# A change to a kernel

A Trainium2 kernel in raw Bass. Each change is traced through the code before it is run; then its result is given, and at the end why.

## The inputs

From the reference program:

~~~python
D_MODEL = 1024
BATCH = 1
SEQ = 512
DEPTH = 1
CHUNK = 64
Q_BLOCK = 128
ROPE_THETA = 500000.0
EPS = 1e-6
NEG = -1e30
MLA_HEADS = 8
MLA_Q_LORA = 384
MLA_KV_LORA = 256
MLA_NOPE = 64
MLA_ROPE = 32
MLA_V = 64
DSA_HEADS = 8
DSA_HEAD_DIM = 64
DSA_ROT = DSA_HEAD_DIM // 4
IDX_HEADS = 8
IDX_DIM = 64
IDX_ROT = IDX_DIM // 4
DSA_TOPK_MAX = 256
N_GROUPS = 8
EXPERTS_PER_GROUP = 4
N_EXPERTS = N_GROUPS * EXPERTS_PER_GROUP
EXPERT_FF = 256
TOPK_IN_GROUP = 2
IN_SIZES = (
    MLA_Q_LORA,
    MLA_KV_LORA,
    MLA_ROPE,
    DSA_HEADS * DSA_HEAD_DIM,
    DSA_HEADS * DSA_HEAD_DIM,
    DSA_HEADS * DSA_HEAD_DIM,
    IDX_HEADS * IDX_DIM,
    IDX_DIM,
    IDX_HEADS,
    D_MODEL,
    D_MODEL,
)
IN_WIDTH = sum(IN_SIZES)
MEM_LEN = 256
HEAD_DIM = 64
SB_HEADS = 8
SB_WIDTH = SB_HEADS * HEAD_DIM
DIL_CONFIG = ((128, 1), (512, 4), (2048, 16))
N_DIL_GROUPS = 3
DIL_HEADS_PER_GROUP = 4
DIL_HEADS = N_DIL_GROUPS * DIL_HEADS_PER_GROUP
DIL_WIDTH = DIL_HEADS * HEAD_DIM
def setup_inputs(seed=0):
    out = dict(first_inputs(seed))
    for name, value in second_inputs(seed + 1).items():
        if name != "x":
            out[name + "_2"] = value
    return out
def setup_inputs(seed=0):
    import zlib
    import numpy as np
    out = dict(_drawn_inputs(seed))
    spreads = {}
    factors = {'mla_q_norm_g': 4.127,
     'mla_kv_norm_g': 3.608,
     'b_router_group': 4.617,
     'b_router_expert': 5.729,
     'g_mix_2': 5.387,
     'g_mem_2': 8.0,
     'g_q_dil_2': 8.0,
     'g_k_dil_2': 8.0,
     'g_q_mem_2': 8.0,
     'g_k_mem_2': 8.0,
     'b_gate_2': 8.0,
     'g_ffn_2': 41.086}
    for name, (base, spread) in spreads.items():
        noise = np.random.default_rng([zlib.crc32(name.encode()), seed]).standard_normal(out[name].shape)
        drawn = base * np.exp(spread * noise) if base else spread * noise
        out[name] = __import__('jax').numpy.asarray(drawn.astype(out[name].dtype))
    for name, factor in factors.items():
        out[name] = (out[name] * factor).astype(out[name].dtype)
    return out
~~~

## The kernel

This version passes the check below. Parts that the changes do not touch are left out, as marked.

~~~python
from contextlib import ExitStack
import numpy as np
import concourse.bass as bass
from concourse import mybir
F32 = mybir.dt.float32
F32R = mybir.dt.float32r
U32 = mybir.dt.uint32
I32 = mybir.dt.int32
ALU = mybir.AluOpType
ACT = mybir.ActivationFunctionType
AX = mybir.AxisListType
EPS = 1e-6
NEG = -1e30
CONST = {}
# ... lines 15 to 18 left out
    CONST[_name] = (_at, _w)
    _at += _w
NCONST = -(-_at // 8) * 8
GAIN = {}
# ... lines 23 to 25 left out
    GAIN[_name] = (_at, _w)
    _at += _w
NGAIN = -(-_at // 8) * 8
def constants():
    f = np.float32
    c = np.zeros((128, NCONST), f)
    def put(name, a):
        o, w = CONST[name]
        c[:a.shape[0], o:o + w] = a.reshape(a.shape[0], w)
# ... lines 35 to 71 left out
def lay(i):
# ... lines 73 to 78 left out
    cq, ckv, kr, qb, kb, vb, qi, ki, wi, ga, gb = np.split(
# ... lines 80 to 114 left out
    consts, bd = constants()
    def put(name, a, rows):
        o, w = GAIN[name]
        g[:, o:o + w] = np.broadcast_to(a[None, :], (128, w)) if rows else a.reshape(w, 128).T
# ... lines 119 to 122 left out
    for name, key in (("qd", "g_q_dil_2"), ("kd", "g_k_dil_2"), ("qm", "g_q_mem_2"), ("km", "g_k_mem_2")):
        put(name, np.tile(i[key][0], 128 // i[key][0].size), False)
# ... lines 125 to 133 left out
        self.sem, self.value, self.base = sem, base, base
    def __call__(self, count):
        return self.sem, self.base + count
    def up(self, by):
        self.value += by
        return self.sem, by
class Own:
    def __init__(self, sem):
        self.sem, self.n = sem, 0
# ... lines 143 to 146 left out
def r(a):
    return a.bitcast(F32R)
def span(k, w=128):
    return slice(w * k, w * k + w)
def program(nc, d, out, sizes):
    ctx = ExitStack()
    with ctx:
        def sb(name, shape, c, dt=F32):
            t = c.enter_context(nc.sbuf_tensor(name, shape, dt))
            return t[(slice(None),) * len(shape)]
# ... lines 157 to 163 left out
        def sem(name, new=False):
            if new or not spare:
                s = Signal(ctx.enter_context(nc.semaphore(name)), 0)
            else:
                s = spare.pop(0)
            if not new:
                taken.append(s)
            return s
# ... lines 172 to 174 left out
        def sems(names, new=False):
            return [sem(n, new) for n in names.split()]
        bank = [ctx.enter_context(nc.psum_tensor(f"bank{k}", [128, 512], F32))[:, :] for k in range(8)]
        C = sb("C", [128, NCONST], ctx)
        X, XC = sb2("X", [128, 4, 1024], ctx)
        HTh = XC.rearrange("p b (k n) -> p (b k) n", k=2)
        G = sb("G", [128, NGAIN], ctx)
        cc = lambda n: C[:, CONST[n][0]:CONST[n][0] + CONST[n][1]]
        gg = lambda n: G[:, GAIN[n][0]:GAIN[n][0] + GAIN[n][1]]
        ident = cc("ident")
        vs, as_ = Own(sem("dve_step").sem), Own(sem("act_step").sem)
        in_x, in_c, in_g = sems("in_x in_c in_g")
        n_sq, n_var, n_root, n_rows, n_turn, n_keptA, n_keptV = sems("n_sq n_var n_root n_rows n_turn n_keptA n_keptV")
        cw = ctx.enter_context(ExitStack())
        HT, HTl = sb2("HT", [128, 8, 512], cw)
        NS = 3
        w_at = nc.sbuf_base
        W2 = [sb2(f"W{k}", [128, 4096], cw) for k in range(NS)]
        w_in = [sem(f"w_in{k}") for k in range(NS)]
        taken.clear()
        offs = np.concatenate([[0], np.cumsum(np.array(sizes) * 128)])
        loaded = [0]
        FREE = {}
        def w_src(n):
            return d["weights"][int(offs[n]):int(offs[n + 1])].rearrange("(p f) -> p f", p=128)
        def load_weights(e, upto):
            for n in range(loaded[0], upto):
                if n >= NS:
                    e.wait_ge(*FREE[n - NS])
                e.dma_start(W2[n % NS][0][:, 0:sizes[n]], w_src(n)).then_inc(*w_in[n % NS].up(16))
            loaded[0] = max(loaded[0], upto)
# ... lines 206 to 219 left out
        def dve_newton(e, o, v, t, inverse=False):
            if not inverse:
                k = vs(e.reciprocal(o, o))
                e.wait_ge(vs.sem, k)
            k = vs(e.tensor_tensor(t, o, o, ALU.mult))
            e.wait_ge(vs.sem, k)
            k = vs(e.tensor_tensor(t, t, v, ALU.mult))
            e.wait_ge(vs.sem, k)
            k = vs(e.tensor_scalar(t, t, -0.5, 1.5, ALU.mult, ALU.add))
            e.wait_ge(vs.sem, k)
            k = vs(e.tensor_tensor(o, o, t, ALU.mult))
            e.wait_ge(vs.sem, k)
# ... lines 232 to 234 left out
        class Norm:
# ... lines 236 to 239 left out
            def act_sums(self, e):
                for b in range(4):
                    e.activation(self.xn[:, b, 0:1024], X[:, b, :], ACT.Square, accum_out=self.ss[:, b:b + 1]).then_inc(*n_sq.up(1))
            def act_root(self, e):
                e.wait_ge(*n_var(self.use + 1))
                e.activation(self.o, self.v, ACT.Sqrt).then_inc(*n_root.up(1))
# ... lines 246 to 248 left out
            def dve_rows(self, e):
                self.dve_scale(e)
                for b in range(4):
                    e.tensor_scalar(self.xn[:, b, 0:1024], X[:, b, :], self.o[:, b:b + 1], None, ALU.mult).then_inc(*n_rows.up(1))
            def pe_turn(self, e):
                for k in range(8):
                    for b in range(4):
                        if k == 0:
                            e.wait_ge(*n_rows(4 * self.turn + b + 1))
                        i = e.transpose(bank[k][:, span(b)], self.xn[:, b, span(k)], ident)
                    i.then_inc(*n_turn.up(1))
            def act_keep(self, e):
                for k in range(0, 8, 2):
                    e.wait_ge(*n_turn(8 * self.turn + k + 1))
                    e.activation(self.dst[:, k, :], bank[k], ACT.Copy, scale=self.gain[:, k:k + 1]).then_inc(*n_keptA.up(1))
            def dve_keep(self, e):
                for k in range(1, 8, 2):
# ... lines 266 to 273 stand in the diff
            def __getitem__(self, at):
                return self.tiles[at[1]][at[0], at[2]]
        ht = lambda k, tb: HT[:, k, span(tb)]
# ... lines 277 to 288 left out
        class Attention:
# ... lines 290 to 380 left out
            def act(self, e, step):
# ... lines 382 to 388 left out
                if 0 <= n < self.n and n % 2 == 0:
                    i, h = self.unit(n)
                    e.wait_ge(*self.turned(n + 1))
# ... lines 392 to 396 left out
                if 0 <= n < self.n:
# ... lines 398 to 401 left out
                    if not self.bias and n >= len(self.P):
                        e.wait_ge(*self.turned(n - len(self.P) + 1))
                    e.activation(p, p if self.bias else self.banks[0][:, 0:kn], ACT.Exp, bias=self.NM[:, n:n + 1],
                                 scale=-1.0 if self.bias else self.scale, accum_out=self.RS[:, n:n + 1]).then_inc(*self.powered.up(1))
            def store(self, e, i, bk):
                kk = self.heads * self.width // 128
                e.activation(self.oT[:, :, span(self.rows(i))], bk[:, 0:128 * kk].rearrange("p (k t) -> p k t", k=kk), ACT.Copy).then_inc(*self.stored.up(1))
            def steps(self):
                return self.n + self.pause * (self.n // self.heads - 1) + 7
        with ExitStack() as c0:
            oTa, oTal = sb2("oTa", [128, 4, 512], c0)
            oTb, oTbl = sb2("oTb", [128, 4, 512], c0)
# ... lines 414 to 451 stand in the diff
                BI = sb("BI", [128, 4, 512], c1)
# ... lines 453 to 459 left out
                c2 = c1.enter_context(ExitStack())
# ... lines 461 to 463 left out
                SU = [sb(f"SU{n}", [128, 768], c2) for n in range(4)]
                wiN = sb("wiN", [128, 4, 8], c2)
                t1, t2 = sb("t1", [128, 128], c2), sb("t2", [128, 128], c2)
                ss, rt, va_, tm = (sb(n, [128, 8], c2) for n in ("ssc", "rtc", "vac", "tmc"))
                M8 = sb("M8", [128, 8], c2)
                r_prod, r_out, r_sq, r_var, r_root, r_work, r_turn, r_keep = sems("r_prod r_out r_sq r_var r_root r_work r_turn r_keep")
# ... lines 470 to 475 stand in the diff
                NORMED = {0: 384, 5: 256}
# ... lines 477 to 481 left out
                def quarter(t, j):
                    c = slice(2 * j * WIDTH[t], (2 * j + 2) * WIDTH[t])
# ... lines 484 to 490 stand in the diff
                    e.activation(r(hi), raw, ACT.Copy).then_inc(*q_hi.up(1))
                def dve_quarter(e, t, j):
                    raw, hi, lo = quarter(t, j)
                    e.wait_ge(*q_hi(4 * t + j + 1))
                    e.tensor_tensor(r(lo), raw, hi, ALU.subtract).then_inc(*q_lo.up(1))
# ... lines 496 to 515 left out
                def dve_index(e, j):
# ... lines 517 to 539 left out
                    if part == 15:
                        vs(e.tensor_scalar(BI[:, i, 0:kn], WA[:, 0:kn], -1.5e30, NEG, ALU.is_gt, ALU.mult))
                for t in range(10):
                    FREE[t] = r_prod(4 * t + 4)
# ... lines 544 to 552 stand in the diff
                                t, tb = divmod(n, 4)
                                if tb == 0:
# ... lines 555 to 560 stand in the diff
                                bk = bank[n % 2][:, 0:nw]
# ... lines 562 to 567 stand in the diff
                                        e.matmul(bk, r(HTl[:, k, a]), r(hi[:, c]), start=k == 0, stop=False)
                                        e.matmul(bk, r(HTh[:, k, a]), r(lo[:, c]), start=False, stop=False)
                                        i = e.matmul(bk, r(HTh[:, k, a]), r(hi[:, c]), start=False, stop=k == 7)
# ... lines 571 to 576 left out
                            if n in at:
# ... lines 578 to 586 left out
                                for g in range(2 if t == 8 else 1):
# ... lines 588 to 592 left out
                                    for j, x in enumerate(srcs):
                                        i = e.transpose(bk[0:p, span(j)], x, ident)
                                i.then_inc(*r_turn.up(1))
                            for u in index_units(step):
                                pe_logits(e, u)
                        e.wait_ge(*i_sum(24))
# ... lines 599 to 606 stand in the diff
                                t, tb = divmod(n, 4)
                                e.wait_ge(*r_prod(n + 1))
# ... lines 609 to 611 left out
                                else:
# ... lines 613 to 620 left out
                                    if t in NORMED:
# ... lines 622 to 625 left out
                                        e.activation(sq[:, 0:NORMED[t]], s[:, 0:NORMED[t]], ACT.Square, accum_out=ss[:, c:c + 1]).then_inc(*r_sq.up(1))
                            n = step - 4
                            if n in at:
# ... lines 629 to 645 left out
                                else:
                                    e.activation({1: qiT, 2: qbT, 3: kbT}[t][:, :, span(tb)], by(b0, 4), ACT.Copy).then_inc(*r_keep.up(1))
                            n = step - 2
                            if 0 <= n < 40 and n // 4 in NORMED:
# ... lines 650 to 652 left out
                                e.activation(rt[:, c:c + 1], va_[:, c:c + 1], ACT.Sqrt).then_inc(*r_root.up(1))
# ... lines 654 to 656 left out
                            if step in (34, 35):
                                e.wait_ge(*FREE[7])
                                e.wait_ge(*r_keep(at[11] + 1))
                                e.activation(qbO[64:128, p, :], qbT[64:128, p, :], ACT.Copy).then_inc(*b_odd.up(1))
                            if step in (36, 37):
                                e.wait_ge(*b_odd(step - 35))
                                e.activation(qbT[64:128, p, :], zero[64:128], ACT.Copy)
                            if step in (38, 39):
                                e.activation(qbO[0:64, p, :], zero[0:64], ACT.Copy)
                            for u in index_units(step):
# ... lines 667 to 674 stand in the diff
                                t, tb = divmod(n, 4)
# ... lines 676 to 678 left out
                                dve_newton(e, o, va_[:, c:c + 1], tm[:, c:c + 1])
# ... lines 680 to 682 left out
                            if n in at:
# ... lines 684 to 694 left out
                                if t in NORMED:
                                    c = tb if t == 0 else 4 + tb
                                    e.wait_ge(*r_sq(c + 1))
                                    e.tensor_scalar(va_[:, c:c + 1], ss[:, c:c + 1], 1.0 / NORMED[t], EPS, ALU.mult, ALU.add).then_inc(*r_var.up(1))
# ... lines 699 to 724 left out
                    def _(e):
                        e.wait_ge(*att_b.scored(32))
                        load_weights(e, 13)
                    @block.tensor
                    def _(e):
                        for step in range(att_b.steps()):
                            att_b.pe(e, step)
                            if step < 5:
                                warm(e, 1, 3)
                            att_a.pe(e, step)
                    @block.vector
                    def _(e):
                        for step in range(att_b.steps()):
                            att_b.dve(e, step)
                            att_a.dve(e, step)
                    @block.scalar
                    def _(e):
                        for step in range(att_b.steps() + 1):
                            att_b.act(e, step)
                            att_a.act(e, step)
            release()
            OUT_BANK = (0, 4, 1, 5, 2, 6, 3, 7)
            class Gates:
# ... lines 748 to 878 left out
                def dve(self, e):
# ... lines 880 to 884 left out
                    for m in range(8):
# ... lines 886 to 901 left out
                        e.tensor_tensor(r(self.YL[:, m, :]), g[0], self.YH[:, m, :], ALU.subtract).then_inc(*self.y_lo.up(1))
                    e.wait_ge(*in_x(self.x_in))
                    for u in range(8):
                        e.wait_ge(*self.x_mm(u + 1))
                        o = X[:, u % 4, span(u // 4, 512)]
                        e.tensor_tensor(o, o, bank[OUT_BANK[u]], ALU.add).then_inc(*self.x_add.up(1))
            with ExitStack() as c1:
# ... lines 909 to 915 stand in the diff
                        e.memset(ZR, 0.0).then_inc(*zeros.up(1))
                    @block.sync
                    def _(e):
                        load_weights(e, 15)
                        e.wait_ge(*zeros(1))
                        for j in range(11):
                            e.dma_start(d["hs"][span(j), :].rearrange("p (r c) -> p r c", r=4),
                                        ZR.unsqueeze(1).to_broadcast([128, 4, 257])).then_inc(*hs_zero.up(16))
                        load_weights(e, 20)
                        e.wait_ge(*g1.gated(16))
                        e.dma_start(X, d["x"].rearrange("(b p) n -> p b n", p=128)).then_inc(*in_x.up(16))
                        load_weights(e, 21)
                        e.wait_ge(*hs_zero(176))
# ... lines 929 to 947 left out
        with ExitStack() as c0:
            second_at = nc.sbuf_base
            XN = sb("XN", [128, 4, 1028], c0)
# ... lines 951 to 1011 left out
            MT = nc.alloc_sbuf_tensor_at("MT", [128, 8, 256], F32, offset=229376 - 8192 - 64)[:, :, :]
# ... lines 1013 to 1019 stand in the diff
                fr_in = sem("fr_in")
# ... lines 1021 to 1026 left out
                RK, RG, SF = sb("RK", [128, 8, 8], c1), sb("RG", [128, 4, 8], c1), sb("SF", [128, 4], c1)
# ... lines 1028 to 1031 left out
                e_logit, e_off, e_exp, e_off2, e_exp2, e_count, e_group, e_slot = sems("e_logit e_off e_exp e_off2 e_exp2 e_count e_group e_slot")
# ... lines 1033 to 1035 left out
                with nc.Block() as block:
                    @block.sync
                    def _(e):
                        e.dma_start(FR, d["frow"]).then_inc(*fr_in.up(16))
                        e.dma_start(ME, d["mem"].rearrange("(b p) n -> p b n", p=128)).then_inc(*me_in.up(16))
                        load_weights(e, 21)
                        load_up(e, 0)
                        e.dma_start(WKV[0], w_src(MK)).then_inc(*kv_in[0].up(16))
                        load_up(e, 1)
                        load_dn(e, 0)
                        load_dn(e, 1)
                        load_dn(e, 2)
                        e.wait_ge(*e_logit(1))
                        load_up(e, 2)
                        e.wait_ge(*scattered(64))
                        for t in (0, 1, NT):
                            load_rows(e, t)
# ... lines 1053 to 1076 left out
                    def _(e):
                        norm.act_sums(e)
                        norm.act_root(e)
                        e.wait_ge(*me_in(16))
                        for b in range(2):
                            if b:
                                e.wait_ge(*k_sq(1))
                            e.activation(msq, ME[:, b, :], ACT.Square, accum_out=sm[:, b:b + 1]).then_inc(*k_sq.up(1))
# ... lines 1085 to 1091 stand in the diff
                        e.activation(EX, EX, ACT.Exp).then_inc(*e_exp.up(1))
                        for k in range(8):
# ... lines 1094 to 1103 left out
                    def _(e):
# ... lines 1105 to 1108 left out
                        for b in range(4):
                            e.scalar_tensor_tensor(XN[:, b, 0:1024], X[:, b, :], norm.o[:, b:b + 1], FR, ALU.mult, ALU.mult).then_inc(*n_rows.up(1))
                        e.wait_ge(*k_sq(2))
                        e.tensor_scalar(vm, sm, 1.0 / 1024, EPS, ALU.mult, ALU.add).then_inc(*k_var.up(1))
                        vs(e.tensor_scalar(G8, cc("iota")[:, 0:8], 128.0, None, ALU.mult))
# ... lines 1114 to 1120 stand in the diff
                        for b in range(2):
                            e.tensor_scalar(ME[:, b, :], ME[:, b, :], rm[:, b:b + 1], None, ALU.mult).then_inc(*k_rows.up(1))
                        dve_up(e, 0)
                        e.wait_ge(*e_logit(1))
                        then(e.tensor_tensor(LG, bank[0][:, 0:160].rearrange("p (t n) -> p t n", t=4),
                                             gg("br").unsqueeze(1).to_broadcast([128, 4, 40]), ALU.add))
# ... lines 1127 to 1129 left out
                        e.tensor_tensor(EX, LG[:, :, 0:8], g8[:, :, 0:1].to_broadcast([128, 4, 8]), ALU.subtract).then_inc(*e_off.up(1))
# ... lines 1131 to 1199 left out
                        then(e.tensor_tensor(IF, cc("rows").unsqueeze(1).to_broadcast([128, NO, 4]), col(GI).to_broadcast([128, NO, 4]), ALU.add))
                        e.tensor_copy(IX, IF.rearrange("p a b -> p (a b)")).then_inc(*e_slot.up(1))
                    @block.gpsimd
                    def _(e):
                        e.wait_ge(vs.sem, gates_in[0])
                        e.wait_ge(*e_slot(1))
                        for tb in range(4):
                            e.indirect_dma_start(HS[:, :], bass.IndirectOffsetOnAxis(ap=SL_[:, tb:tb + 1], axis=0), XN[:, tb, :], None).then_inc(*scattered.up(16))
# ... lines 1208 to 1212 left out
            yg_in = sems("yg_in0 yg_in1 yg_in2 yg_in3", True)
# ... lines 1214 to 1229 left out
            def dve_build(e, t, part):
# ... lines 1231 to 1233 left out
                e.tensor_tensor(r(HXl[place(t) - 1][:, s, :]), bank[3].rearrange("p (a b) -> p a b", a=4), HXh[place(t) - 1][:, s, :], ALU.subtract).then_inc(*m_hxl.up(1))
            out_at = second_at + 57408
# ... lines 1236 to 1242 stand in the diff
            WM, WMr = (nc.alloc_sbuf_tensor_at(n, [128, 4096], F32, offset=second_at)[:, :] for n in ("WM", "WMr"))
            WVH = nc.alloc_sbuf_tensor_at("WVH", [128, 4096], F32, offset=out_at + 24576)[:, :]
            SECOND = [(W2[0][0], UP[1][1], W2[0][1]), (W2[1][0], UP[0][1], W2[1][1]), (W2[2][0], WVH, W2[2][1]), (WM, UP[1][1], WMr)]
# ... lines 1246 to 1249 left out
            def load_job(e, t):
                if t >= 26:
                    e.wait_ge(*j_mm(4 * (t - 26) + 4))
                e.dma_start(JW[t % 2][0][:, 0:sizes[t]], w_src(t)).then_inc(*w_in[t % NS].up(16))
# ... lines 1254 to 1260 left out
            def dve_job(e, t, part):
                c = span(part, sizes[t] // 2)
                e.wait_ge(*jw_hi(2 * (t - 24) + part + 1))
                e.tensor_tensor(r(JW[t % 2][2][:, c]), JW[t % 2][0][:, c], JW[t % 2][1][:, c], ALU.subtract).then_inc(*jw_lo.up(1))
# ... lines 1265 to 1338 left out
            def dve_second(e, g):
                raw, hi, lo = SECOND[g]
                for n in range(2):
                    e.wait_ge(*qw_hi(2 * g + n + 1))
                    e.tensor_tensor(r(lo[:, span(n, 2048)]), raw[:, span(n, 2048)], hi[:, span(n, 2048)], ALU.subtract).then_inc(*qw_lo.up(1))
            def act_two_norms(e):
# ... lines 1345 to 1347 left out
                for tb in range(4):
                    e.wait_ge(*m_add(tb + 1))
                    e.activation(DN[tb // 2][0][:, span(tb % 2, 1024)], X[:, tb, :], ACT.Square, accum_out=SQ[:, tb:tb + 1]).then_inc(*f_sq.up(1))
                    e.wait_ge(*f_gain(tb + 1))
                    e.activation(rows2[:, tb, :], XN[:, tb, 0:1024], ACT.Square, accum_out=SQ[:, 4 + tb:5 + tb]).then_inc(*f_sq.up(1))
                e.wait_ge(*f_var(1))
# ... lines 1354 to 1363 stand in the diff
            def dve_two_norms(e):
                e.wait_ge(*f_sq(8))
                k = vs(e.tensor_scalar(VA[:, 0:4], SQ[:, 0:4], 1.0 / 1024, EPS, ALU.mult, ALU.add))
                e.wait_ge(vs.sem, k)
                k = vs(e.tensor_scalar(TM[:, 0:4], VA[:, 0:4], EPS, None, ALU.mult))
# ... lines 1369 to 1372 left out
                for b in range(4):
                    e.tensor_scalar(rows2[:, b, :], XN[:, b, 0:1024], RT[:, 4 + b:5 + b], None, ALU.mult).then_inc(*n_rows.up(1))
                for k in range(8):
                    e.wait_ge(*h2_hi(k + 1))
                    e.scalar_tensor_tensor(r(HTl[:, k, :]), bank[k], norm2.gain[:, k:k + 1], HTh[:, k, :], ALU.mult, ALU.subtract).then_inc(*h2_lo.up(1))
# ... lines 1378 to 1419 left out
            with nc.Block() as block:
# ... lines 1421 to 1542 left out
                def _(e):
# ... lines 1544 to 1575 left out
                    for u in range(0, 16, 2):
# ... lines 1577 to 1582 left out
                        dst, scale = second_out(u)
                        e.activation(dst, bank[u % 8], ACT.Copy, scale=scale).then_inc(*q_keptA.up(1))
                @block.vector
                def _(e):
# ... lines 1587 to 1615 left out
                    for u in range(1, 16, 2):
# ... lines 1617 to 1622 left out
                        dst, scale = second_out(u)
                        e.tensor_scalar(dst, bank[u % 8], scale, None, ALU.mult).then_inc(*q_keptV.up(1))
        release()
        with ExitStack() as c0:
# ... lines 1627 to 1653 left out
            with ExitStack() as c1:
# ... lines 1655 to 1823 left out
                def act_jobs(e, step):
# ... lines 1825 to 1833 left out
                    if 0 <= n < 16:
                        g, tb = divmod(n, 4)
                        dst, gain, j0 = (dqT, dkT)[g // 2], gg(("qd", "kd")[g // 2]), 3 * (g % 2)
# ... lines 1837 to 1900 left out
                    def _(e):
                        for t in range(26, 31):
                            load_job(e, t)
                        e.wait_ge(*j_turn(16))
                        e.wait_ge(*j_var(16))
                        e.dma_start(BD, d["bd"]).then_inc(*bd_in.up(16))
                        e.wait_ge(*j_mm(24))
                        load_early(e, 0)
                        e.wait_ge(*j_mm(28))
                        load_early(e, 1)
                        for s in range(3):
                            store_early(e, s)
                    @block.tensor
                    def _(e):
                        for step in range(41):
                            pe_stick(e, step)
                            pe_jobs(e, step)
                            if 28 <= step < 40:
                                if step in (28, 32):
                                    e.wait_ge(*j_out(27 + (step - 28) // 4))
                                for p in range(2 * step - 56, 2 * step - 54):
                                    pe_early(e, p)
                    @block.scalar
                    def _(e):
                        exp_and_ln(e)
                        for step in range(42):
                            if step in EARLY_AT:
                                act_early(e, EARLY_AT.index(step))
                            act_stick(e, step)
                            act_jobs(e, step)
                    @block.vector
                    def _(e):
                        for step in range(41):
                            dve_stick(e, step)
                            dve_jobs(e, step)
                            if step in EARLY_AT:
                                dve_early(e, EARLY_AT.index(step))
                            if step in (32, 36, 40):
                                s = (step - 32) // 4
                                wait_early_out(e, s)
                                e.tensor_copy(ZG[s % 2], bank[EB[s]]).then_inc(*e_out.up(1))
# ... lines 1942 to 2093 left out
                    def _(e):
                        for step in range(STEPS):
                            pe_memory(e, step)
                            for p in range(filled[step], filled[step + 1]):
                                if p == 64:
                                    e.wait_ge(*att_m.stored(4))
                                pe_early(e, p)
                            att_d.pe(e, step)
                        pe_mix(e)
                    @block.scalar
                    def _(e):
                        exp_and_ln(e)
                        for step in range(STEPS + 1):
                            if step in SPLITS:
                                act_early(e, SPLITS[step])
                            if step in OUTS:
                                act_early_out(e, OUTS[step])
                            act_memory(e, step)
                            att_d.act(e, step)
                        act_mix(e)
                    @block.vector
                    def _(e):
                        e.wait_ge(*bd_in(16))
                        for step in range(STEPS):
                            dve_memory(e, step)
                            att_d.dve(e, step)
                            if step in SPLITS:
                                dve_early(e, SPLITS[step])
                        dve_mix(e)
            ca.close()
            release()
            class Late:
# ... lines 2126 to 2327 left out
                def dve_y(self, e, n):
                    e.wait_ge(*self.y_hi(n + 1))
                    e.tensor_tensor(r(self.YL[:, UNIT[n], :]), self.SG[n % 2][0], self.YH[:, UNIT[n], :], ALU.subtract).then_inc(*self.y_lo.up(1))
                def dve(self, e):
# ... lines 2332 to 2338 left out
                    for i in range(4):
# ... lines 2340 to 2347 left out
                        self.dve_mix(e, n + 1)
# ... lines 2349 to 2355 stand in the diff
                        e.tensor_tensor(o, o, bank[OUT_BANK[u]], ALU.add).then_inc(*self.x_add.up(1))
            MIX_AT = {(1, 3): range(4), (2, 4): range(4, 6)}
            SPLIT_AT = {0: 1, 2: 2, 1: 3}
            with ExitStack() as c1:
                g2 = Late(c1)
                with nc.Block() as block:
# ... lines 2362 to 2369 left out
        with ExitStack() as c0:
# ... lines 2371 to 2375 left out
            RR = 4
            RG = [sb(f"RG{n}", [128, 1024], c0) for n in range(RR)]
            cu = c0.enter_context(ExitStack())
            cu_at = nc.sbuf_base
            HH_, HL_ = (sb(n, [128, 8, 512], cu) for n in ("HTh", "HTl"))
# ... lines 2381 to 2478 left out
            def dve_gate(e, g):
                e.wait_ge(*g_hi(g + 1))
                e.tensor_tensor(r(GL[g % 2]), AV[g % 2], GH[g % 2], ALU.subtract).then_inc(*g_lo.up(1))
# ... lines 2482 to 2487 left out
            def dve_v(e, n):
                c = span(n % 2, 512)
                e.wait_ge(*v_hi(n + 1))
                e.tensor_tensor(r(VR[n // 2 % 2][1][:, :, c]), VR[n // 2 % 2][0][:, :, c], VH[n % 3], ALU.subtract).then_inc(*v_lo.up(1))
            with ExitStack() as cx:
                IA = sb("IA", [128, 3, NT3], cx)
                TS_at = nc.sbuf_base
                TS = sb("TS", [128, 4, 8, 2, 16], cx)
                TF = sb("TF", [128, 4, 8, 2, 16], cx)
# ... lines 2497 to 2499 left out
                QH = [sub(VR[1][1], n) for n in range(2)]
# ... lines 2501 to 2507 stand in the diff
                    if h >= 2:
                        e.wait_ge(*p_q(2 * h - 2))
                    e.dma_start(QW[h % 2][0], w_src(49 + 2 * h)).then_inc(*qw_in[h % 2].up(16))
                def load_keys(e, h):
                    if h >= 3:
                        e.wait_ge(*p_sc(4 * h - 8))
                    e.dma_start(QS[h % 3], w_src(50 + 2 * h)).then_inc(*qs_in[h % 3].up(16))
# ... lines 2515 to 2519 left out
                def dve_q(e, h):
                    e.wait_ge(*p_wh(h + 1))
                    e.tensor_tensor(r(QW[h % 2][1]), QW[h % 2][0], QH[h % 2], ALU.subtract).then_inc(*p_wl.up(1))
# ... lines 2523 to 2715 left out
                rows = lambda step: range(0 if step == 0 else round(turns[step - 1]), round(turns[step]))
# ... lines 2717 to 2763 left out
                with nc.Block() as block:
                    @block.sync
                    def _(e):
# ... lines 2767 to 2803 left out
                        rows = out.rearrange("(b p) n -> p b n", p=128)
# ... lines 2805 to 2813 left out
                    def _(e):
                        e.wait_ge(*r_ids(1))
                        for q in range(256):
                            pool_row(e, q)
                    @block.tensor
                    def _(e):
                        warm(e, 6, 7)
                        norm.pe_turn(e)
                        e.wait_ge(*n_keptV(4 + 4))
                        warm(e, 5, 0)
                        e.wait_ge(*n_keptV(4 + 8))
# ... lines 2825 to 2840 left out
                    def _(e):
                        norm.act_sums(e)
# ... lines 2843 to 2849 stand in the diff
                            for q in firsts(step):
# ... lines 2851 to 2950 left out
~~~

## The check

Each version is built for the chip and then run in the instruction-level simulator with its race detector on. The run must end, and the outputs must be finite and agree with the reference within bounds. A version can fail by a data race, a semaphore race, a deadlock, NaN or inf, wrong values, a read of memory that it has not written, or a refusal by the build. The simulator fills memory that was never written with NaN and refuses most reads of bytes that still belong to an earlier tile.

## Change 1, to the kernel above

~~~diff
--- before.py
+++ after.py
@@ -266,8 +266,8 @@
                     e.wait_ge(*n_turn(8 * self.turn + k + 1))
                     e.tensor_scalar(self.dst[:, k, :], bank[k], self.gain[:, k:k + 1], None, ALU.mult).then_inc(*n_keptV.up(1))
             def wait(self, e):
-                e.wait_ge(*n_keptA(4 * self.turn))
-                e.wait_ge(*n_keptV(4 * self.turn))
+                e.wait_ge(*n_keptA(4 * self.turn + 4))
+                e.wait_ge(*n_keptV(4 * self.turn + 4))
         class RowsOf:
             def __init__(self, tiles):
                 self.tiles = tiles
@@ -414,38 +414,6 @@
             cqT = sb("cqT", [128, 3, 512], c0)
             krN = sb("krN", [128, 4, 32], c0)
             with ExitStack() as c1:
-                norm = Norm(c1, "mix", 0, 0, None, "mix")
-                t_hi, t_lo = sems("t_hi t_lo")
-                with nc.Block() as block:
-                    @block.sync
-                    def _(e):
-                        e.dma_start(X, d["x"].rearrange("(b p) n -> p b n", p=128)).then_inc(*in_x.up(16))
-                        e.dma_start(C, d["consts"]).then_inc(*in_c.up(16))
-                        e.dma_start(G, d["gains"]).then_inc(*in_g.up(16))
-                        load_weights(e, 3)
-                    @block.scalar
-                    def _(e):
-                        e.wait_ge(*in_x(16))
-                        norm.act_sums(e)
-                        norm.act_root(e)
-                        e.wait_ge(*in_g(16))
-                        e.wait_ge(*n_rows(4))
-                        for k in range(8):
-                            e.wait_ge(*n_turn(k + 1))
-                            e.activation(r(HTh[:, k, :]), bank[k], ACT.Copy, scale=norm.gain[:, k:k + 1]).then_inc(*t_hi.up(1))
-                    @block.vector
-                    def _(e):
-                        e.wait_ge(*in_x(16))
-                        norm.dve_rows(e)
-                        e.wait_ge(*in_g(16))
-                        for k in range(8):
-                            e.wait_ge(*t_hi(k + 1))
-                            e.scalar_tensor_tensor(r(HTl[:, k, :]), bank[k], norm.gain[:, k:k + 1], HTh[:, k, :], ALU.mult, ALU.subtract).then_inc(*t_lo.up(1))
-                    @block.tensor
-                    def _(e):
-                        e.wait_ge(*in_c(16))
-                        norm.pe_turn(e)
-            with ExitStack() as c1:
                 qbT = sb("qbT", [128, 4, 512], c1)
                 kbT = sb("kbT", [128, 4, 512], c1)
                 vb = sb("vb", [128, 4, 512], c1)
@@ -470,6 +438,48 @@
                 i_logit, i_relu, i_sum = sems("i_logit i_relu i_sum")
                 q_hi, q_lo, b_odd = sems("q_hi q_lo b_odd")
                 qbO = W2[1][0][:, 0:2048].rearrange("p (j n) -> p j n", j=4)
+                xm = [t.rearrange("p a n -> p (a n)")[:, span(b, 1024)] for t in (vb, BI) for b in range(2)]
+                m_ss, m_o, m_v, m_t = (sb(n, [128, 4], c2) for n in ("ssmix", "rtmix", "vamix", "tmmix"))
+                m_sq, m_var, m_root, m_rows, m_turn, m_hi, m_lo = sems("m_sq m_var m_root m_rows m_turn m_hi m_lo")
+                in_id, in_g0 = sems("in_id in_g0")
+                x_in, w0_in = [sem(f"x_in{n}") for n in range(4)], [sem(f"w0_in{n}") for n in range(3)]
+                first_gain = gg("mix")
+                def act_squares(e, g):
+                    for b in (2 * g, 2 * g + 1):
+                        e.wait_ge(*x_in[b](16))
+                        e.activation((kbT, qbT)[g].rearrange("p a n -> p (a n)")[:, span(b % 2, 1024)], xm[b], ACT.Square, accum_out=m_ss[:, b:b + 1]).then_inc(*m_sq.up(1))
+                    e.wait_ge(*m_var(g + 1))
+                    e.activation(m_o[:, span(g, 2)], m_v[:, span(g, 2)], ACT.Sqrt).then_inc(*m_root.up(1))
+                def dve_roots(e, g):
+                    c = span(g, 2)
+                    e.wait_ge(*m_sq(2 * g + 2))
+                    e.tensor_scalar(m_v[:, c], m_ss[:, c], 1.0 / 1024, EPS, ALU.mult, ALU.add).then_inc(*m_var.up(1))
+                def dve_rows(e, g):
+                    c = span(g, 2)
+                    e.wait_ge(*m_root(g + 1))
+                    dve_newton(e, m_o[:, c], m_v[:, c], m_t[:, c])
+                    for b in (2 * g, 2 * g + 1):
+                        e.tensor_scalar(xm[b], xm[b], m_o[:, b:b + 1], None, ALU.mult).then_inc(*m_rows.up(1))
+                turned = lambda g, k: bank[k][:, 0:256] if g == 0 else bank[2 + k // 2][:, span(k % 2, 256)]
+                def pe_turns(e, g):
+                    for k in range(8):
+                        for b in range(2):
+                            e.wait_ge(*m_rows(2 * g + b + 1))
+                            i = e.transpose(turned(g, k)[:, span(b)], xm[2 * g + b][:, span(k)], ident)
+                        if g == 0 or k % 2:
+                            i.then_inc(*m_turn.up(1))
+                def act_columns(e, g):
+                    for k in range(8):
+                        e.wait_ge(*m_turn(k + 1 if g == 0 else 9 + k // 2))
+                        i = e.activation(r(HTh[:, k, span(g, 256)]), turned(g, k), ACT.Copy, scale=first_gain[:, k:k + 1])
+                        if g == 0 or k % 2:
+                            i.then_inc(*m_hi.up(1))
+                def dve_columns(e, g):
+                    for k in range(8):
+                        e.wait_ge(*m_hi(k + 1 if g == 0 else 9 + k // 2))
+                        i = e.scalar_tensor_tensor(r(HTl[:, k, span(g, 256)]), turned(g, k), first_gain[:, k:k + 1], HTh[:, k, span(g, 256)], ALU.mult, ALU.subtract)
+                        if g == 0 or k % 2:
+                            i.then_inc(*m_lo.up(1))
                 KK = [8, 8, 8, 8, 8, 8, 3, 3, 2, 2]
                 WIDTH = [488, 512, 512, 512, 512, 256, 384, 384, 512, 512]
                 DIRECT = {4: vb, 9: va}
@@ -484,7 +494,9 @@
                     return weight(t)[:, c], RH[t % 2][:, c], W2[t % NS][1][:, c]
                 def act_quarter(e, t, j):
                     raw, hi, lo = quarter(t, j)
-                    if j == 0:
+                    if t == 0:
+                        e.wait_ge(*(w0_in[j](16) if j < 3 else w_in[0](16)))
+                    elif j == 0:
                         wait_weight(e, t)
                         if t >= 2:
                             e.wait_ge(*r_prod(4 * t - 4))
@@ -544,9 +556,28 @@
                 with nc.Block() as block:
                     @block.sync
                     def _(e):
+                        rows = d["x"].rearrange("(b p) n -> p b n", p=128)
+                        put = lambda c: (C[:, c], d["consts"][:, c])
+                        id0, id1 = CONST["ident"][0], CONST["ident"][0] + CONST["ident"][1]
+                        assert id0 == 0
+                        for b in range(4):
+                            e.dma_start(xm[b], rows[:, b, :]).then_inc(*x_in[b].up(16))
+                            if b == 1:
+                                e.dma_start(*put(slice(0, id1))).then_inc(*in_id.up(16))
+                        g0 = slice(GAIN["mix"][0], GAIN["mix"][0] + GAIN["mix"][1])
+                        e.dma_start(G[:, g0], d["gains"][:, g0]).then_inc(*in_g0.up(16))
+                        for j in range(4):
+                            c = slice(2 * j * 488, (2 * j + 2) * 488)
+                            e.dma_start(W2[0][0][:, c], w_src(0)[:, c]).then_inc(*(w0_in[j] if j < 3 else w_in[0]).up(16))
+                        loaded[0] = 1
+                        e.dma_start(*put(slice(id1, NCONST))).then_inc(*in_c.up(16))
+                        assert g0.start == 0
+                        e.dma_start(G[:, g0.stop:NGAIN], d["gains"][:, g0.stop:NGAIN]).then_inc(*in_g.up(16))
                         load_weights(e, 10)
                     @block.tensor
                     def _(e):
+                        e.wait_ge(*in_id(16))
+                        pe_turns(e, 0)
                         for step in range(45):
                             n = step
                             if n < 40:
@@ -555,6 +586,11 @@
                                     wait_weight(e, t)
                                     if t in (6, 8):
                                         e.wait_ge(*r_keep(at[4 * (t - 6 if t == 6 else 5) + 3] + 1))
+                                if n == 1:
+                                    pe_turns(e, 1)
+                                    e.wait_ge(*in_c(16))
+                                if n == 2:
+                                    e.wait_ge(*m_lo(12))
                                 if n >= 2:
                                     e.wait_ge(*r_out(n - 1))
                                 w, nw = weight(t), WIDTH[t]
@@ -562,6 +598,8 @@
                                 if t < 6:
                                     hi, lo = RH[t % 2], W2[t % NS][1]
                                     for k in range(8):
+                                        if n == 0:
+                                            e.wait_ge(*m_lo(k + 1))
                                         if tb == 0 and k % 2 == 0:
                                             e.wait_ge(*q_lo(4 * t + k // 2 + 1))
                                         a, c = span(tb), span(k, nw)
@@ -599,8 +637,16 @@
                         warm(e, 5, 7)
                     @block.scalar
                     def _(e):
+                        e.add_instruction(mybir.InstLoadActFuncSet(name=nc.get_next_instruction_name(), engine=mybir.EngineType.Activation, act_func_set_id=3))
+                        act_squares(e, 0)
+                        act_squares(e, 1)
+                        e.wait_ge(*in_g0(16))
+                        act_columns(e, 0)
                         for j in range(4):
                             act_quarter(e, 0, j)
+                        act_columns(e, 1)
+                        e.wait_ge(*in_g(16))
+                        e.wait_ge(*in_c(16))
                         for step in range(45):
                             n = step - 1
                             if 0 <= n < 40:
@@ -667,8 +713,19 @@
                                 act_relu(e, u)
                     @block.vector
                     def _(e):
-                        for j in range(4):
-                            dve_quarter(e, 0, j)
+                        dve_roots(e, 0)
+                        dve_rows(e, 0)
+                        dve_roots(e, 1)
+                        e.wait_ge(*in_g0(16))
+                        dve_columns(e, 0)
+                        dve_quarter(e, 0, 0)
+                        dve_quarter(e, 0, 1)
+                        dve_rows(e, 1)
+                        dve_quarter(e, 0, 2)
+                        dve_quarter(e, 0, 3)
+                        dve_columns(e, 1)
+                        e.wait_ge(*in_g(16))
+                        e.wait_ge(*in_c(16))
                         for step in range(45):
                             n = step - 3
                             if 0 <= n < 40 and n // 4 in NORMED:
@@ -909,7 +966,7 @@
                 ZR = sb("ZR", [128, 257], c1)
                 zeros, hs_zero = sems("zeros hs_zero")
                 g1 = Gates(c1, "1", lambda m: 10 + m, (18, 19), [((oTa, oTal), 4, lambda m: (10 + m, 2048)), ((oTb, oTbl), 4, lambda m: (10 + m, 2560))], 256, None,
-                           x_in=32)
+                           x_in=16)
                 with nc.Block() as block:
                     @block.gpsimd
                     def _(e):
@@ -1013,7 +1070,7 @@
             me_in, k_sq, k_var, k_root, k_rows, k_turn, k_kept, kv_mm, kv_out, kv_done = sems(
                 "me_in k_sq k_var k_root k_rows k_turn k_kept kv_mm kv_out kv_done")
             with ExitStack() as c1:
-                norm = Norm(c1, "ffn", 1, 1, HT, "ffn", rows=XN)
+                norm = Norm(c1, "ffn", 0, 0, HT, "ffn", rows=XN)
                 ME, msq = sb("ME", [128, 2, 1024], c1), sb("msq", [128, 1024], c1)
                 sm, rm, vm, tm2 = (sb(n, [128, 2], c1) for n in ("sm2", "rm2", "vm2", "tmm2"))
                 FR = sb("FR", [128, 1024], c1)
@@ -1085,7 +1142,7 @@
                         e.wait_ge(*k_var(1))
                         e.activation(rm, vm, ACT.Sqrt).then_inc(*k_root.up(1))
                         for k in range(0, 8, 2):
-                            e.wait_ge(*n_turn(8 + k + 1))
+                            e.wait_ge(*n_turn(k + 1))
                             e.activation(HT[:, k, :], bank[k], ACT.Copy).then_inc(*n_keptA.up(1))
                         act_up(e, 0)
                         e.wait_ge(*e_off(1))
@@ -1114,7 +1171,7 @@
                         vs(e.tensor_scalar(GX, cc("iota")[:, 0:8], 128.0, -128.0 * (NT - 1), ALU.mult, ALU.add))
                         vs(e.tensor_scalar(T3, cc("iota")[:, 0:3], 128.0, 128.0, ALU.mult, ALU.add))
                         for k in range(1, 8, 2):
-                            e.wait_ge(*n_turn(8 + k + 1))
+                            e.wait_ge(*n_turn(k + 1))
                             e.tensor_copy(HT[:, k, :], bank[k]).then_inc(*n_keptV.up(1))
                         e.wait_ge(*k_root(1))
                         dve_newton(e, rm, vm, tm2)
@@ -1236,7 +1293,7 @@
             qT, kT, svs = (nc.alloc_sbuf_tensor_at(f"s{x}T", [128, 4, 512], F32, offset=out_at + 8192 * n)[:, :, :] for n, x in enumerate("qkv"))
             rows2 = UP[0][0].rearrange("p (b n) -> p b n", b=4)
             SQ, VA, RT, TM = (SLU[0][:, span(n, 8)] for n in range(4))
-            norm2 = Norm(c0, "mix2", None, 2, None, "mix2", rows=rows2)
+            norm2 = Norm(c0, "mix2", None, 1, None, "mix2", rows=rows2)
             f_gain, f_sq, f_var, f_root, f_fin, q_mm, q_keptA, q_keptV = sems("f_gain f_sq f_var f_root f_fin q_mm q_keptA q_keptV")
             h2_hi, h2_lo, qw_hi, qw_lo = sems("h2_hi h2_lo qw_hi qw_lo")
             m_in, xs_done, mq_done = sem("m_in"), sem("xs_done"), sem("mq_done")
@@ -1354,10 +1411,10 @@
                 e.activation(RT, VA, ACT.Sqrt).then_inc(*f_root.up(1))
                 act_memory_product(e, 3)
                 for k in range(8):
-                    e.wait_ge(*n_turn(16 + k + 1))
+                    e.wait_ge(*n_turn(8 + k + 1))
                     e.activation(r(HTh[:, k, :]), bank[k], ACT.Copy, scale=norm2.gain[:, k:k + 1]).then_inc(*h2_hi.up(1))
                 act_second(e, 1)
-                e.wait_ge(*n_rows(12))
+                e.wait_ge(*n_rows(8))
                 for tb in range(4):
                     e.activation(XN[:, tb, 0:1024], XN[:, tb, 0:1024], ACT.Copy, scale=RT[:, tb:tb + 1]).then_inc(*f_fin.up(1))
                 act_second(e, 2)
@@ -2349,7 +2406,7 @@
                         self.dve_branch(e, n + 3)
                         self.dve_y(e, n + 1)
                     self.dve_out_split(e, 1)
-                    e.wait_ge(*in_x(48))
+                    e.wait_ge(*in_x(32))
                     for u in range(8):
                         e.wait_ge(*self.x_mm(u + 1))
                         o = X[:, u % 4, span(u // 4, 512)]
@@ -2501,7 +2558,7 @@
                 QT = [RG[n].rearrange("p (a t) -> p a t", a=2) for n in range(2)]
                 SC = [RG[2][:, span(n, 256)].rearrange("p (a b) -> p a b", a=2) for n in range(4)]
                 QS = [RG[3][:, span(n, 256)] for n in range(3)]
-                norm = Norm(cx, "ffn2", 2, 3, None, "ffn2", rows=RowsOf(RG))
+                norm = Norm(cx, "ffn2", 1, 2, None, "ffn2", rows=RowsOf(RG))
                 p_wh, p_wl, p_q, p_qt, p_sc, p_sk, p_top = sems("p_wh p_wl p_q p_qt p_sc p_sk p_top")
                 qw_in, qs_in = [sem(f"qw_in{n}") for n in range(2)], [sem(f"qs_in{n}") for n in range(3)]
                 def load_q(e, h):
@@ -2843,7 +2900,7 @@
                         norm.act_root(e)
                         act_q(e, 0)
                         for k in range(8):
-                            e.wait_ge(*n_turn(24 + k + 1))
+                            e.wait_ge(*n_turn(16 + k + 1))
                             e.activation(r(HH_[:, k, :]), bank[k], ACT.Copy, scale=norm.gain[:, k:k + 1]).then_inc(*n_keptA.up(1))
                         act_u(e, 0)
                         for step in range(NQ + NM):
~~~

### Trace

**Step 1. Hunks in order.**
- `Norm.wait`: thresholds move from `4 * turn` to `4 * turn + 4` on `n_keptA`/`n_keptV`.
- The first block is removed. It held the X/C/G loads, `load_weights(e, 3)`, norm "mix", `t_hi`/`t_lo`, and its closing barrier.
- New helpers: `xm` (views of `vb`, `BI`), four [128,4] tiles, 16 semaphores, `turned` over banks 0-7 and then 2-5.
- `act_quarter`: for t = 0 it waits on `w0_in[j]` or `w_in[0]`.
- Sync: split DMAs for x, C, G and weight 0; `loaded[0] = 1`.
- Tensor, scalar, vector: the norm is interleaved with products n = 0..2.
- Renumbering: `x_in=16`, `in_x(32)`, ffn 0/0, mix2 turn 1, ffn2 1/2, `n_turn` and `n_rows` literals.

**Step 2. Storage of x.** `xm[0..1]` are the halves of `vb`, `xm[2..3]` those of `BI`. Each tile is 4·512 = 2048 columns, so two spans of 1024 fit exactly. Each is filled by its own DMA with its own semaphore `x_in[b]`. Is X read before it is loaded? `HTh` is a view of `XC`, and the printed next reader of X as x is the gate's `x_add`, behind `in_x(self.x_in)` after the reload. `HTh` is written before products read it, so X need not hold x here.

**Step 3. Norm, group 0.** ACT waits `x_in[0](16)`, squares `xm[0]` into `kbT[0:1024]` with `m_ss[0]`, m_sq = 1; b = 1 gives 2. DVE `dve_roots(0)` waits m_sq 2, writes `m_v[0:2]`, m_var = 1. ACT takes the root, m_root = 1. DVE waits 1, then `dve_newton`, whose last line waits on `vs.sem`, so the pointer scalar `m_o[:, b]` is not stale. In-place `xm[b]` scaling: is the DMA write ordered before DVE? ACT waited for it and raised m_sq afterwards, and DVE waited on m_sq, which also covers ACT's own read.

**Step 4. Group 1.** ACT squares b = 2, 3 into `qbT` (m_sq = 4) and waits m_var(2). DVE reaches `dve_roots(1)` after `dve_rows(0)`, which needs only m_root(1), already given. No cycle. `dve_rows(1)` comes after quarters 0 and 1 and waits m_root(2). The dump areas in `kbT` and `qbT` are distinct per b. Their next printed ACT write (`r_keep`) lies behind `r_turn`, which follows PE, which follows m_rows, which follows m_sq.

**Step 5. PE group 0.** `in_id(16)` covers C[:, 0:128], the identity. For k = 0: waits m_rows 1 and 2, writes bank 0 columns 0:128 and 128:256, m_turn = 1; k = 7 gives 8. ACT k waits m_turn(k+1), writes `HTh[:, k, 0:256]`, m_hi = k+1. DVE waits that, reads the same bank and writes `HTl`, m_lo = k+1. ACT and DVE never share a bank at once, and PE has moved to another bank.

**Step 6. Product n = 0 against bank 0.** k = 0 waits m_lo(1) and q_lo(1) before the matmul into `bank[0]`, so both readers of bank 0 are done. At k = 7 it has waited m_lo(8) and q_lo(4). q_lo 3 and 4 come from DVE after `dve_rows(1)`, which waits only for m_root(2); q_hi 1..4 come from ACT before `act_columns(1)`. Can this product end? Yes, neither engine needs PE's group 1 up to there.

**Step 7. n = 1.** `pe_turns(e, 1)` waits m_rows 3 and 4 and writes banks 2..5: k = 0 in bank 2 [0:256], k = 1 in bank 2 [256:512], then m_turn = 9; k = 7 in bank 5 gives 12. Readers of banks 2..5 from group 0 ended by m_lo(8), as did bank 1's. ACT waits 9 + k//2, so for k = 0 both halves of bank 2 are written before any read. m_hi = 9 after k = 1; DVE for k = 0, 1 waits 9, while ACT moves to bank 3. The even-k write carries no increment, but ScalarE is strict FIFO and the increment on the odd-k instruction follows it; likewise on VectorE.

**Step 8. n = 1 and n = 2 operands.** n = 1 reads tokens 128..255, group 0. n = 2 reads 256..383 after `m_lo(12)`. Products use banks 0 and 1 while banks 2..5 are read. PE's transposes of `SU` results come only at later steps, after PE passed m_lo(12). Does `r_out(1)` at n = 2 close a cycle? ACT enters its loop after `act_columns(1)`, `in_g` and `in_c`; these need m_turn(12), issued before n = 1's product.

**Step 9. Reuse of `vb` and `BI`.** `vb` is a DIRECT output at t = 4, n = 16, after PE's reads for group 0. `BI` is written by DVE in `dve_index`, which depends on later products; PE read `xm[2..3]` before n = 1.

**Step 10. Weight 0.** Quarters are 976 columns, 3904 in all. ACT waits `w0_in[0..2]` and for j = 3 `w_in[0](16)`. PE's `wait_weight` waits on the semaphore of quarter 3, and each `q_lo` wait proves its quarter. Load 3 raises `w_in[0]` to 32 behind `FREE[0] = r_prod(4)`, after the 16-waits passed. Loads 1 and 2 go to untouched slots. The placement of `RH` is left out.

**Step 11. Constants.** Gains "mix" arrive under `in_g0`, awaited by ACT and DVE before the columns. The rest are under `in_c` and `in_g`, awaited by ACT and DVE before their loops, and `in_c` by PE at n = 1. The destinations are disjoint slices; the asserts require ident and mix to start at 0, and the tables are left out.

**Step 12. Renumbering.** The old block gave n_rows 4, n_turn 8, n_var 1, and no n_kept. New ffn: n_turn 1..8, n_rows 1..4, n_keptA 4, and `wait` gives 0+4 = 4. mix2: n_turn 9..16, n_rows to 8. ffn2: turn 2 waits n_turn 17..24, and use 1 waits n_var(2). The unchanged `n_keptV(4 + 4)` and `(4 + 8)` still fit, since the removed block raised no kept counter. in_x goes 16, then 32.

**Step 13. Build side.** The four tiles add 64 payload bytes per partition. Semaphores: 16 against 2 earlier; all go to `taken`, and later phases draw from `spare`. The total cannot be formed. `InstLoadActFuncSet` with id 3: the Trainium skill does not say which functions set 3 holds, but the page "ScalarE: Activation LUTs" says the back end normally puts a load before each activation that needs one. The operands are ordinary: transposes fp32 to PSUM, DVE with one PSUM tensor input.

**Step 14. Weighing.** No printed line leaves a fault. The riskiest access is group 1's transposes into banks 2..5, closed by `e.wait_ge(*m_lo(k + 1))` at n = 0. Left over are the table load, the semaphore total and counter literals in unprinted lines. The version is expected to pass.

Verdict before the run: it passes the check (chance of passing: 85 in 100).

### Result

The version passed the check. It also gave the right result on a Trainium2 chip.

## Why change 1 passed

A near version failed with a semaphore race:

~~~text
SemaphoreRace: PE (I-92) waits for semaphore $103 in_c >= 16, which can be met by SP (I-63) (incremented it to 16) and also by SP (I-71) (incremented it to 32): on hardware the wait may pass after either.
~~~

From that version to this one (the hunks that bear on the fault; 2 others are left out):

~~~diff
--- before.py
+++ after.py
@@ -442,4 +442,5 @@
                 m_ss, m_o, m_v, m_t = (sb(n, [128, 4], c2) for n in ("ssmix", "rtmix", "vamix", "tmmix"))
                 m_sq, m_var, m_root, m_rows, m_turn, m_hi, m_lo = sems("m_sq m_var m_root m_rows m_turn m_hi m_lo")
+                in_id, in_g0 = sems("in_id in_g0")
                 x_in, w0_in = [sem(f"x_in{n}") for n in range(4)], [sem(f"w0_in{n}") for n in range(3)]
                 first_gain = gg("mix")
@@ -563,7 +564,7 @@
                             e.dma_start(xm[b], rows[:, b, :]).then_inc(*x_in[b].up(16))
                             if b == 1:
-                                e.dma_start(*put(slice(0, id1))).then_inc(*in_c.up(16))
+                                e.dma_start(*put(slice(0, id1))).then_inc(*in_id.up(16))
                         g0 = slice(GAIN["mix"][0], GAIN["mix"][0] + GAIN["mix"][1])
-                        e.dma_start(G[:, g0], d["gains"][:, g0]).then_inc(*in_g.up(16))
+                        e.dma_start(G[:, g0], d["gains"][:, g0]).then_inc(*in_g0.up(16))
                         for j in range(4):
                             c = slice(2 * j * 488, (2 * j + 2) * 488)
@@ -576,5 +577,5 @@
                     @block.tensor
                     def _(e):
-                        e.wait_ge(*in_c(16))
+                        e.wait_ge(*in_id(16))
                         pe_turns(e, 0)
                         for step in range(45):
@@ -588,5 +589,5 @@
                                 if n == 1:
                                     pe_turns(e, 1)
-                                    e.wait_ge(*in_c(32))
+                                    e.wait_ge(*in_c(16))
                                 if n == 2:
                                     e.wait_ge(*m_lo(12))
@@ -640,11 +641,11 @@
                         act_squares(e, 0)
                         act_squares(e, 1)
-                        e.wait_ge(*in_g(16))
+                        e.wait_ge(*in_g0(16))
                         act_columns(e, 0)
                         for j in range(4):
                             act_quarter(e, 0, j)
                         act_columns(e, 1)
-                        e.wait_ge(*in_g(32))
-                        e.wait_ge(*in_c(32))
+                        e.wait_ge(*in_g(16))
+                        e.wait_ge(*in_c(16))
                         for step in range(45):
                             n = step - 1
@@ -716,5 +717,5 @@
                         dve_rows(e, 0)
                         dve_roots(e, 1)
-                        e.wait_ge(*in_g(16))
+                        e.wait_ge(*in_g0(16))
                         dve_columns(e, 0)
                         dve_quarter(e, 0, 0)
@@ -724,6 +725,6 @@
                         dve_quarter(e, 0, 3)
                         dve_columns(e, 1)
-                        e.wait_ge(*in_g(32))
-                        e.wait_ge(*in_c(32))
+                        e.wait_ge(*in_g(16))
+                        e.wait_ge(*in_c(16))
                         for step in range(45):
                             n = step - 3
~~~

It holds because each early DMA now has a semaphore of its own. The easiest place to break was the split constants load. PE needs only the identity for `pe_turns(e, 0)`, while the remainder of `C` is still in flight.

In the near version both parts raised `in_c` by 16, and PE waited `in_c(16)`. The message names PE (I-92), met by SP (I-63) at 16 or SP (I-71) at 32. I-63 is likely the identity part and I-71 the remainder. The skill page on DMA gives the same hazard: with two DMAs in flight on one semaphore, one DMA's engine completions can fill the other's count, so the wait may pass with part of the identity missing.

Here `e.dma_start(*put(slice(0, id1))).then_inc(*in_id.up(16))` and `e.wait_ge(*in_id(16))` meet one to one, and `in_c(16)` now means only the remainder. `in_g0` does the same for the "mix" gains. The near run stopped at `in_c`, so the shared `in_g` was not run to a message.

The two hunks left out of the diff above were also not run to a message. In this version the counts agree: ffn raises `n_keptA` to 4 and `wait` asks for 4, and mix2 at turn 1 uses `n_rows` 5 to 8.

The trace in hindsight. The forecast was right. Steps 5 and 11 decided it: they tie `in_id(16)` to the identity, `in_g0` to the "mix" gains, and `in_c` and `in_g` to the rest. They did not say that a shared semaphore would make the 16-wait ambiguous, and step 14 named the bank 2 to 5 transposes as riskiest instead. Recounted: 7 + 2 + 4 + 3 = 16 semaphores, 8 · 488 = 3904 columns, `m_turn` 8 then 12.

Steps 10, 11, 12 and 13 leaned on left-out lines: the placement of `RH`, the tables, unprinted counter literals and the semaphore total. The pass and the right chip result settle those for this version, with the activation table load.

To carry over. When one load is split into several DMAs so that compute can start on the first part, check that each part which is waited for separately, while another may be in flight whose increment is ordered neither after that wait nor after the part's own increment, has its own semaphore, and that later thresholds are recounted.
